# Attention stage: transposed softmax weights evacuated by different engines, with the tensor queue reordered and the evacuation semaphores split per group

A Trainium2 kernel in raw Bass, reviewed for correctness before it was run.

## The reference

~~~python
import jax, jax.numpy as jnp
from jax import lax
import numpy as np
D_MODEL = 1024
BATCH = 1
SEQ = 128
DEPTH = 1
DEC_BATCH = 1
DEC_SEQ = 1024
PAST_LEN = 256
GRID_W = 64
GLA_HEADS = 4
GLA_DV = (D_MODEL // 2) // GLA_HEADS
GLA_DK = GLA_DV // 2
GLA_GATE_RANK = 16
GLA_GATE_NORM = 16.0
GLA_CHUNK = 64
HEAD_DIM = 64
ATT_HEADS = (D_MODEL // 2) // HEAD_DIM
KV_HEADS = ATT_HEADS // 4
Q_BLOCK = 128
ROPE_THETA = 10000.0
ROPE_AXIS_PAIRS = HEAD_DIM // 4
N_EXPERTS = 32
TOP_K = 4
EXPERT_FF = D_MODEL
SWIGLU_LIMIT = 7.0
SWIGLU_ALPHA = 1.702
RMS_EPS = 1e-6
SPLIT_SIZES = (GLA_HEADS * GLA_DK, GLA_HEADS * GLA_DK, GLA_HEADS * GLA_DV, GLA_HEADS * GLA_DV,
               GLA_GATE_RANK, GLA_GATE_RANK,
               ATT_HEADS * HEAD_DIM, KV_HEADS * HEAD_DIM, KV_HEADS * HEAD_DIM)
D_IN = sum(SPLIT_SIZES)
D_MIX = GLA_HEADS * GLA_DV + ATT_HEADS * HEAD_DIM
kernel_name = "hybrid_gla_gqa_moe_diffusion_step"
def rms_norm(x, g):
    xf = x.astype(jnp.float32)
    y = xf * lax.rsqrt(jnp.mean(xf * xf, axis=-1, keepdims=True) + RMS_EPS)
    return (y * g.astype(jnp.float32)).astype(x.dtype)
def axial_rope(n_tok):
    rows = n_tok // GRID_W
    r, col = jnp.meshgrid(jnp.arange(rows), jnp.arange(GRID_W), indexing='ij')
    r = r.reshape(-1).astype(jnp.float32)
    col = col.reshape(-1).astype(jnp.float32)
    inv = 1.0 / (ROPE_THETA ** (jnp.arange(ROPE_AXIS_PAIRS, dtype=jnp.float32) / ROPE_AXIS_PAIRS))
    ang = jnp.concatenate([r[:, None] * inv, col[:, None] * inv], axis=-1)
    return jnp.cos(ang), jnp.sin(ang)
def apply_rope(x, cos, sin):
    xf = x.astype(jnp.float32).reshape(*x.shape[:-1], HEAD_DIM // 2, 2)
    x1, x2 = xf[..., 0], xf[..., 1]
    c = cos[None, :, None, :]
    s = sin[None, :, None, :]
    out = jnp.stack([x1 * c - x2 * s, x1 * s + x2 * c], axis=-1)
    return out.reshape(x.shape).astype(x.dtype)
def gla_chunked(q, k, v, log_a, s0):
    b_, h_, L, _ = q.shape
    n = L // GLA_CHUNK
    def chunks(t):
        return jnp.moveaxis(t.reshape(b_, h_, n, GLA_CHUNK, t.shape[-1]), 2, 0)
    lower = jnp.tril(jnp.ones((GLA_CHUNK, GLA_CHUNK), dtype=bool))[:, :, None]
    def step(S, xs):
        qc, kc, vc, gc = xs
        cum = jnp.cumsum(gc, axis=2)
        o_inter = jnp.einsum('bhik,bhkv->bhiv', qc * jnp.exp(cum), S)
        rel = jnp.exp(jnp.where(lower, cum[:, :, :, None, :] - cum[:, :, None, :, :], -jnp.inf))
        scores = jnp.einsum('bhik,bhjk,bhijk->bhij', qc, kc, rel)
        o_intra = jnp.einsum('bhij,bhjv->bhiv', scores, vc)
        last = cum[:, :, -1:, :]
        S = (jnp.exp(last[:, :, 0, :])[..., None] * S
             + jnp.einsum('bhjk,bhjv->bhkv', kc * jnp.exp(last - cum), vc))
        return S, o_inter + o_intra
    s_fin, o = lax.scan(step, s0, (chunks(q), chunks(k), chunks(v), chunks(log_a)))
    o = jnp.moveaxis(o, 0, 2).reshape(b_, h_, L, v.shape[-1])
    return o, s_fin
def block_attention(q, k, v):
    B, Sq, H, D = q.shape
    kvh = k.shape[2]
    g = H // kvh
    nq = Sq // Q_BLOCK
    qb = jnp.moveaxis(q.reshape(B, nq, Q_BLOCK, kvh, g, D), 1, 0)
    scale = HEAD_DIM ** -0.5
    def one(qblk):
        s = jnp.einsum('bqkgd,bskd->bkgqs', qblk, k, preferred_element_type=jnp.float32) * scale
        p = jax.nn.softmax(s, axis=-1).astype(v.dtype)
        return jnp.einsum('bkgqs,bskd->bqkgd', p, v)
    o = lax.map(one, qb)
    return jnp.moveaxis(o, 0, 1).reshape(B, Sq, H * D)
def token_mixer(h, w_in, w_gate_f, b_gate_f, w_gate_b, b_gate_b, gla_norm, q_norm, k_norm, w_out,
                rope, ctx_k, ctx_v, s0_f, s0_b):
    B, S, _ = h.shape
    proj = h @ w_in
    qa, ka, va, ga, lr_f, lr_b, qb, kb, vb = jnp.split(
        proj, np.cumsum(SPLIT_SIZES)[:-1].tolist(), axis=-1)
    def heads(t, n):
        return t.reshape(B, S, n, -1).transpose(0, 2, 1, 3).astype(jnp.float32)
    qa = heads(qa, GLA_HEADS) * (GLA_DK ** -0.5)
    ka = heads(ka, GLA_HEADS)
    va = heads(va, GLA_HEADS)
    la_f = heads(jax.nn.log_sigmoid((lr_f @ w_gate_f + b_gate_f).astype(jnp.float32)) / GLA_GATE_NORM, GLA_HEADS)
    la_b = heads(jax.nn.log_sigmoid((lr_b @ w_gate_b + b_gate_b).astype(jnp.float32)) / GLA_GATE_NORM, GLA_HEADS)
    o_f, s_f = gla_chunked(qa, ka, va, la_f, s0_f)
    o_r, s_b = gla_chunked(qa[:, :, ::-1], ka[:, :, ::-1], va[:, :, ::-1], la_b[:, :, ::-1], s0_b)
    o_gla = (o_f + o_r[:, :, ::-1]).transpose(0, 2, 1, 3)
    o_gla = rms_norm(o_gla, gla_norm) * jax.nn.silu(ga.reshape(B, S, GLA_HEADS, GLA_DV).astype(jnp.float32))
    o_gla = o_gla.reshape(B, S, GLA_HEADS * GLA_DV).astype(h.dtype)
    qh = rms_norm(qb.reshape(B, S, ATT_HEADS, HEAD_DIM), q_norm)
    kh = rms_norm(kb.reshape(B, S, KV_HEADS, HEAD_DIM), k_norm)
    vh = vb.reshape(B, S, KV_HEADS, HEAD_DIM)
    if rope is None:
        o_att = block_attention(qh, kh, vh)
    else:
        cos, sin = rope
        keys = jnp.concatenate([apply_rope(kh, cos, sin), ctx_k.astype(kh.dtype)], axis=1)
        vals = jnp.concatenate([vh, ctx_v.astype(vh.dtype)], axis=1)
        o_att = block_attention(apply_rope(qh, cos, sin), keys, vals)
    out = jnp.concatenate([o_gla, o_att.astype(h.dtype)], axis=-1) @ w_out
    return out, kh, vh, s_f, s_b
def moe_ffn(h, w_router, b_router, w_gu, b_gu, w_down, b_down):
    B, S, D = h.shape
    tok = h.reshape(-1, D)
    n_tok = tok.shape[0]
    logits = (tok @ w_router + b_router).astype(jnp.float32)
    top_logit, top_e = lax.top_k(logits, TOP_K)
    gate_w = jax.nn.softmax(top_logit, axis=-1)
    flat_e = top_e.reshape(-1)
    order = jnp.argsort(flat_e)
    e_sorted = flat_e[order]
    src = order // TOP_K
    group_sizes = jnp.bincount(flat_e, length=N_EXPERTS).astype(jnp.int32)
    xs = tok[src]
    gu = lax.ragged_dot(xs, w_gu, group_sizes) + b_gu[e_sorted]
    g, u = gu[:, :EXPERT_FF], gu[:, EXPERT_FF:]
    g = jnp.minimum(g, SWIGLU_LIMIT)
    u = jnp.clip(u, -SWIGLU_LIMIT, SWIGLU_LIMIT)
    act = (u + 1) * (g * jax.nn.sigmoid(SWIGLU_ALPHA * g))
    out = lax.ragged_dot(act, w_down, group_sizes) + b_down[e_sorted]
    out = out * gate_w.reshape(-1)[order][:, None].astype(out.dtype)
    y = jax.ops.segment_sum(out, src, num_segments=n_tok)
    return y.reshape(B, S, D)
def trunk_layer(x, cond, w_ada, b_ada, norm_mix, mix_p, norm_ffn, ffn_p, rope, ctx_k, ctx_v, s0_f, s0_b):
    m = (jax.nn.silu(cond) @ w_ada + b_ada)[:, None, :]
    sh1, sc1, g1, sh2, sc2, g2 = jnp.split(m, 6, axis=-1)
    h = rms_norm(x, norm_mix) * (1 + sc1) + sh1
    mo, k_c, v_c, s_f, s_b = token_mixer(h, *mix_p, rope, ctx_k, ctx_v, s0_f, s0_b)
    x = x + g1 * mo
    h = rms_norm(x, norm_ffn) * (1 + sc2) + sh2
    x = x + g2 * moe_ffn(h, *ffn_p)
    return x, k_c, v_c, s_f, s_b
def setup_inputs(seed: int = 0) -> dict:
    key = jax.random.key(seed)
    ks = jax.random.split(key, 32)
    def nrm(k, shape, s):
        return jax.random.normal(k, shape, jnp.float32) * s
    def gain(k, shape):
        return 1.0 + 0.02 * jax.random.normal(k, shape, jnp.float32)
    return {
        'x_prompt': nrm(ks[0], (BATCH, SEQ, D_MODEL), 1.0),
        'x_sample': nrm(ks[1], (DEC_BATCH, DEC_SEQ, D_MODEL), 1.0),
        'c': nrm(ks[2], (DEC_BATCH, D_MODEL), 1.0),
        'cache_k': nrm(ks[3], (DEC_BATCH, DEPTH, PAST_LEN, KV_HEADS, HEAD_DIM), 1.0),
        'cache_v': nrm(ks[4], (DEC_BATCH, DEPTH, PAST_LEN, KV_HEADS, HEAD_DIM), 1.0),
        'state_gla_fwd': nrm(ks[5], (DEC_BATCH, DEPTH, GLA_HEADS, GLA_DK, GLA_DV), 0.5),
        'state_gla_bwd': nrm(ks[6], (DEC_BATCH, DEPTH, GLA_HEADS, GLA_DK, GLA_DV), 0.5),
        'c_ctx': nrm(ks[7], (D_MODEL,), 1.0),
        'w_ada': nrm(ks[8], (DEPTH, D_MODEL, 6 * D_MODEL), D_MODEL ** -0.5),
        'b_ada': nrm(ks[9], (DEPTH, 6 * D_MODEL), 0.02),
        'norm_mix': gain(ks[10], (DEPTH, D_MODEL)),
        'w_in': nrm(ks[11], (DEPTH, D_MODEL, D_IN), D_MODEL ** -0.5),
        'w_gate_f': nrm(ks[12], (DEPTH, GLA_GATE_RANK, GLA_HEADS * GLA_DK), GLA_GATE_RANK ** -0.5),
        'b_gate_f': nrm(ks[13], (DEPTH, GLA_HEADS * GLA_DK), 0.1),
        'w_gate_b': nrm(ks[14], (DEPTH, GLA_GATE_RANK, GLA_HEADS * GLA_DK), GLA_GATE_RANK ** -0.5),
        'b_gate_b': nrm(ks[15], (DEPTH, GLA_HEADS * GLA_DK), 0.1),
        'gla_norm': gain(ks[16], (DEPTH, GLA_DV)),
        'q_norm': gain(ks[17], (DEPTH, HEAD_DIM)),
        'k_norm': gain(ks[18], (DEPTH, HEAD_DIM)),
        'w_out': nrm(ks[19], (DEPTH, D_MIX, D_MODEL), D_MIX ** -0.5),
        'norm_ffn': gain(ks[20], (DEPTH, D_MODEL)),
        'w_router': nrm(ks[21], (DEPTH, D_MODEL, N_EXPERTS), D_MODEL ** -0.5),
        'b_router': nrm(ks[22], (DEPTH, N_EXPERTS), 0.01),
        'w_gu': nrm(ks[23], (DEPTH, N_EXPERTS, D_MODEL, 2 * EXPERT_FF), D_MODEL ** -0.5),
        'b_gu': nrm(ks[24], (DEPTH, N_EXPERTS, 2 * EXPERT_FF), 0.01),
        'w_down': nrm(ks[25], (DEPTH, N_EXPERTS, EXPERT_FF, D_MODEL), EXPERT_FF ** -0.5),
        'b_down': nrm(ks[26], (DEPTH, N_EXPERTS, D_MODEL), 0.01),
        'final_norm': gain(ks[27], (D_MODEL,)),
    }
def reference(x_prompt, x_sample, c, cache_k, cache_v, state_gla_fwd, state_gla_bwd, c_ctx,
              w_ada, b_ada, norm_mix, w_in, w_gate_f, b_gate_f, w_gate_b, b_gate_b, gla_norm,
              q_norm, k_norm, w_out, norm_ffn, w_router, b_router, w_gu, b_gu, w_down, b_down,
              final_norm):
    bp = x_prompt.shape[0]
    zero_state = jnp.zeros((bp, GLA_HEADS, GLA_DK, GLA_DV), jnp.float32)
    cond_ctx = jnp.broadcast_to(c_ctx, (bp, D_MODEL))
    rope = axial_rope(x_sample.shape[1])
    xp, xs = x_prompt, x_sample
    new_k, new_v, new_sf, new_sb = [], [], [], []
    for l in range(DEPTH):
        mix_p = (w_in[l], w_gate_f[l], b_gate_f[l], w_gate_b[l], b_gate_b[l], gla_norm[l],
                 q_norm[l], k_norm[l], w_out[l])
        ffn_p = (w_router[l], b_router[l], w_gu[l], b_gu[l], w_down[l], b_down[l])
        xp, k_l, v_l, sf_l, sb_l = trunk_layer(xp, cond_ctx, w_ada[l], b_ada[l], norm_mix[l], mix_p,
                                               norm_ffn[l], ffn_p, None, None, None,
                                               zero_state, zero_state)
        new_k.append(k_l)
        new_v.append(v_l)
        new_sf.append(sf_l)
        new_sb.append(sb_l)
        xs, _, _, _, _ = trunk_layer(xs, c, w_ada[l], b_ada[l], norm_mix[l], mix_p, norm_ffn[l], ffn_p,
                                     rope, cache_k[:, l], cache_v[:, l],
                                     state_gla_fwd[:, l].astype(jnp.float32),
                                     state_gla_bwd[:, l].astype(jnp.float32))
    y_prompt = rms_norm(xp, final_norm)
    y_sample = rms_norm(xs, final_norm)
    new_cache_k = jnp.stack(new_k, axis=1).astype(x_prompt.dtype)
    new_cache_v = jnp.stack(new_v, axis=1).astype(x_prompt.dtype)
    new_state_gla_fwd = jnp.stack(new_sf, axis=1).astype(x_prompt.dtype)
    new_state_gla_bwd = jnp.stack(new_sb, axis=1).astype(x_prompt.dtype)
    return (y_prompt, y_sample, new_cache_k, new_cache_v, new_state_gla_fwd, new_state_gla_bwd)
_drawn_inputs = setup_inputs
def setup_inputs(seed=0):
    import zlib
    import numpy as np
    out = dict(_drawn_inputs(seed))
    spreads = {}
    factors = {'state_gla_fwd': 44.27,
     'state_gla_bwd': 39.358,
     'gla_norm': 2.672,
     'q_norm': 8.0,
     'k_norm': 2.814,
     'b_gu': 8.0,
     'b_down': 25.321,
     'final_norm': 30.671,
     'cache_k': 8.0,
     'cache_v': 8.0,
     'b_router': 3.139}
    for name, (base, spread) in spreads.items():
        noise = np.random.default_rng([zlib.crc32(name.encode()), seed]).standard_normal(out[name].shape)
        drawn = base * np.exp(spread * noise) if base else spread * noise
        out[name] = __import__('jax').numpy.asarray(drawn.astype(out[name].dtype))
    for name, factor in factors.items():
        out[name] = (out[name] * factor).astype(out[name].dtype)
    return out
~~~

## The kernel before

This version passed the check below.

Parts that the change does not touch are left out, as marked.

~~~python
import concourse.bass as bass
from concourse import mybir
from contextlib import ExitStack, contextmanager
P = 128
class Chain:
    def __init__(self, eng, sem):
        self.eng, self.sem, self.base, self.n = eng, sem, 0, 0
    def start(self, base=0):
        self.base, self.n = base, 0
    def link(self, ins):
        ins.then_inc(self.sem, 1)
        self.n += 1
        self.eng.wait_ge(self.sem, self.base + self.n)
def trunk_kernel(nc, t_in, t_out):
    F32, I32, U32 = mybir.dt.float32, mybir.dt.int32, mybir.dt.uint32
    ALU, ACT, AX = mybir.AluOpType, mybir.ActivationFunctionType, mybir.AxisListType
    ds = bass.ds
    DM = t_in["x_sample"].shape[2]
    KT = DM // P
    NS = t_in["x_sample"].shape[1] // P
    NT = NS + 1
    TOK = NT * P
    DIN = t_in["w_in"].shape[2]
    HD = t_in["q_norm"].shape[1]
    NH, GH, DV = 8, 4, P
    NKV = t_in["cache_k"].shape[3]
    NC = t_in["cache_k"].shape[2] // P
    RANK = t_in["w_gate_f"].shape[1]
    NE = t_in["w_router"].shape[2]
    TOPK = 4
    FF = t_in["w_down"].shape[2]
    EPS = 1e-6
    H = 512
    KEYS = (NS + NC) * P
    C_LR, C_QB, C_KB = 1536, 1568, 2080
    LISTW = TOK
    PADS = P
    UNIT = 64
    CHUNKS = 12
    EARLY = 6
    DELAY = 3
    MAX_UNITS = TOK * TOPK // UNIT + NE
    BF = mybir.dt.bfloat16
    hid = lambda name, shape, dt=F32: nc.dram_tensor(name, shape, dt, kind="Internal").ap()
# ... lines 45 to 60 left out
    with ctx:
        W = 53200
        AR = ctx.enter_context(nc.sbuf_tensor("arena", [P, W], F32))
        PS = ctx.enter_context(nc.psum_tensor("psum", [P, 8 * H], F32))
        sems = {}
        def sem(name):
            if name not in sems:
                sems[name] = nc.alloc_semaphore(name=name)
            return sems[name]
        @contextmanager
        def stage(keep):
# ... lines 72 to 80 left out
            for n in done:
                nc.release_semaphore(sems.pop(n))
# ... lines 83 to 124 left out
        RING_A = [r3(ar(4608 + 4096 * i, 4096), KT) for i in range(4)]
# ... lines 126 to 136 left out
        UX = ar(27008, NT * H).rearrange("p (g u c) -> p g u c", g=NT, u=4)
        ag = [ar(27008 + H * g, H) for g in (0, 1, 8, 2, 7, 3, 6, 4, 5)]
        S0 = r3(ar(31616, H), 4)
        RING_B = [r3(ar(32128 + 4096 * i, 4096), KT) for i in range(2)]
# ... lines 141 to 187 left out
        WG = [ar(at, 2 * P, LR1) for at in (19584, 20992)]
# ... lines 189 to 220 left out
        W_PIECES = ((C_LR, 32 + H), (C_KB, 2 * P), (0, H), (512, H), (1024, H))
        with stage("pads_out gate_w_in") as block:
# ... lines 223 to 260 left out
            def _(act):
# ... lines 262 to 279 left out
                for i in range(2, 4):
                    for k, mods in enumerate((mAc, mA)):
                        act.wait_ge(sem("mod1_summed"), 2 * i + k + 1)
                        nc.scalar.activation(mods[1][:, ADA1[i] * H:(ADA1[i] + 1) * H], bank(6 + k), ACT.Copy).then_inc(sem("shift_kept"), 1)
                act.dma_start(list_d.rearrange("(p a) w -> p (a w)", p=P), t_in["list_pads"].rearrange("(p a) w -> p (a w)", p=P)).then_inc(sem("pads_out"), 16)
                def body(g, b, n, latent):
# ... lines 286 to 293 left out
                    wait(act, sem("lr_transposed"), g)
                    nc.scalar.activation(lrs, bank(3, 32), ACT.Copy).then_inc(sem("lr_staged"), 1)
                    nc.scalar.activation(va[:, ds(g, 1), :], bank(3, P, 32 + P).unsqueeze(1), ACT.Copy).then_inc(sem("va_kept"), 1)
                    nc.scalar.activation(sq[:, H:H + P], bank(3, P, 32), ACT.Square).then_inc(sem("kb_squared"), 1)
                    wait(act, sem("x_transposed"), g + 2)
                    wait(act, sem("proj_ga"), g)
                    nc.scalar.activation(hT[nb], PS[:, 0:DM], ACT.Copy).then_inc(sem("hT_ready"), 1)
                    wait(act, sem("proj_qk"), g + 1)
                    wait(act, sem("qk_transposed"), g)
                    nc.scalar.activation(qks, bank(4), ACT.Copy).then_inc(sem("qk_staged"), 1)
                    wait(act, sem("qk_transposed"), g + 1)
                    nc.scalar.activation(qkT[:, :, ds(g * P, P)], r3(bank(7), 4), ACT.Copy).then_inc(sem("qkT_kept"), 1)
                    wait(act, sem("proj_ga"), g + 1)
                    wait(act, sem("ga_kept"), g)
                    nc.scalar.activation(sg, bank(6), ACT.Sigmoid).then_inc(sem("ga_sig"), 1)
                    wait(act, sem("lr_transposed"), g + 1)
                    nc.scalar.activation(kaT[:, ds(g * P, P)], bank(7, P), ACT.Copy)
                    nc.scalar.activation(lrT[:, ds(g * P, P)], PS[0:32, 7 * H + P:7 * H + 2 * P], ACT.Copy).then_inc(sem("lrT_kept"), 1)
                act.wait_ge(sem("x_transposed"), 1)
                nc.scalar.activation(hT[0], PS[:, 0:DM], ACT.Copy).then_inc(sem("hT_ready"), 1)
                tiles(act, body)
            @block.gpsimd
            def _(pool):
# ... lines 317 to 335 left out
                def body(g, b, n, latent):
# ... lines 337 to 345 left out
                    if latent:
                        wait(pool, sem("qk_weighted"), g * 2 + 2)
                        wait(pool, sem(f"rope_in{b}"), (n if b else n - 1) * 16)
                        S2 = rope[b][:, HD:2 * HD]
                        pairs = lambda ap, o: ap.rearrange("p (h c two) -> p h c two", h=NH + NKV, two=2)[:, :, :, o]
# ... lines 351 to 360 left out
            def _(dve):
# ... lines 362 to 395 left out
                def body(g, b, n, latent):
# ... lines 397 to 405 left out
                    if latent:
                        C2 = rope[b][:, 0:HD]
                        wait(dve, sem("qk_weighted"), g * 2 + 2)
                        wait(dve, sem(f"rope_in{b}"), (n if b else n - 1) * 16)
                        own.link(nc.vector.tensor_tensor(r3(sq, NH + NKV), r3(qw, NH + NKV),
                                                         C2.unsqueeze(1).broadcast_to([P, NH + NKV, HD]), ALU.mult))
# ... lines 412 to 428 left out
            def _(pe):
# ... lines 430 to 456 left out
                def ada_sum(i):
                    pe.wait_ge(sem("part1_kept"), i + 1)
                    for k, c in enumerate((1, 0)):
                        if i:
                            pe.wait_ge(sem("scale_kept" if i <= 2 else "shift_kept"), 2 * (i - 1) % 4 + k + 1)
                        nc.tensor.matmul(bank(6 + k), sel1[:, c:c + 1].broadcast_to([P, P]), parts1[i], start=True, stop=True).then_inc(sem("mod1_summed"), 1)
                ada_part(0)
# ... lines 464 to 468 left out
                def body(g, b, n, latent):
                    wait(pe, sem("hT_ready"), g + 1)
                    wait(pe, sem("qk_scaled"), g)
                    loaded = lambda k: None if latent else pe.wait_ge(sem(f"w_in_in{k}"), 16)
                    loaded(0)
                    project(b, 2, 0, C_QB, H, "proj_qb")
# ... lines 475 to 502 left out
        NADA = 8
        FIRST, SECOND = (0, 1, 8, 2, 7, 3, 6, 4, 5), (0, 5, 4, 6, 3, 7, 2, 8, 1)
        STEPS = tuple((d, g) for f, b in zip(range(1, NS), range(NS, 1, -1)) for d, g in ((0, f), (1, b)))
# ... lines 506 to 513 left out
        with stage("pads_out cache_in") as block:
# ... lines 515 to 562 left out
            def _(act):
# ... lines 564 to 580 left out
                def keep_turned(i):
                    act.wait_ge(sem("kf_turned"), i + 1)
                    act.wait_ge(sem("sums_made"), i)
                    nc.scalar.activation(kTM, bank(2), ACT.Copy).then_inc(sem("kTM_made"), 1)
                def ada_keep(n):
                    act.wait_ge(sem("ada_parted"), n + 1)
                    act.wait_ge(sem("ada_summed"), n)
                    nc.scalar.activation(part, bank(6), ACT.Copy).then_inc(sem("part_kept"), 1)
                def ada_row(n):
                    if n in (4, 5):
                        return
                    act.wait_ge(sem("ada_summed"), n + 1)
                    if n >= 2:
                        act.wait_ge(sem(f"rows_out{n % 2}"), 16 * (n // 2))
                    nc.scalar.activation(mrow2[n % 2], bank(7)[0:2, :], ACT.Copy).then_inc(sem("mod2_ready"), 1)
                def square(s):
                    act.wait_ge(sem("gla_made"), s + 1)
# ... lines 598 to 655 left out
            def _(dve):
# ... lines 657 to 660 left out
                def decay(i):
# ... lines 662 to 672 left out
                    nc.vector.tensor_tensor(to[:, 0], p4[:, 0:2], bc(c_f, P), ALU.subtract)
                    nc.vector.tensor_tensor(to[:, 1], bc(c_b, P), l4[:, 2:4], ALU.subtract)
                    nc.vector.tensor_copy(vecs[:, 0, :, g], last)
                    nc.vector.tensor_copy(vecs[:, 2, 0:2, g], c_f)
# ... lines 677 to 748 left out
            def _(pe):
                pe.wait_ge(sem("gate_w_in"), 64)
                def gates(i):
# ... lines 752 to 757 left out
                    last.then_inc(sem("z_made"), 1)
                def turn(i):
                    g = FIRST[i]
                    pe.wait_ge(sem("kf_made"), i + 1)
# ... lines 762 to 790 left out
                def score(s):
# ... lines 792 to 799 left out
                    last.then_inc(sem("gla_scored"), 1)
                def mix(s):
                    g = SECOND[s]
                    pe.wait_ge(sem("gla_done"), max(s - 1, 0))
# ... lines 804 to 806 left out
                    for q in range(2):
                        out = lambda half: bank(o_bank(s) + half, P, q * P)
                        if s:
                            for u in (q, 2 + q):
# ... lines 811 to 813 left out
                        for half in range(2):
                            h = 2 * q + half
                            for u in (q, 2 + q):
                                last = nc.tensor.matmul(out(half), sc[s % 2][half][:, u * P:(u + 1) * P], v_all[:, g, h * DV:(h + 1) * DV],
                                                        start=(s == 0 and u == q), stop=(u == 2 + q))
                    last.then_inc(sem("gla_made"), 1)
                for i in range(5):
# ... lines 821 to 823 left out
                for i in range(NT):
# ... lines 825 to 828 left out
                    if i == NT - 1:
                        score(0)
                    turn(i)
                    if i < NADA:
                        ada_sum(i)
                    sums(i)
                for s in range(NT):
                    if s + 1 < NT:
                        score(s + 1)
                    if s == 1:
                        pe.wait_ge(sem("added"), NT)
                    mix(s)
        SCALE = float(HD) ** -0.5
        RG = NH // NKV
        PAIRS = NS * RG
        BLOCKS = NS + NC
        T_BANKS, O_BANK = (5, 6), 7
        heads_rows = lambda v: slice(HD * v, HD * v + HD)
        def cycles(eng, cycle):
            for r in range(1, RG):
                cycle(0, r)
            with eng.Fori(1, NS) as t:
                for r in range(RG):
                    cycle(t, r)
            cycle(NS, 0)
            cycle(NS, 1)
        scores_on = lambda t: not isinstance(t, int) or t < NS
        mixes_on = lambda t, r: not isinstance(t, int) or t * RG + r >= 2
        turns_on = lambda t, r: not isinstance(t, int) or t * RG + r <= PAIRS
        closes = lambda t, r, at: r == at and not (isinstance(t, int) and t == 0)
        t_bank = lambda m, i: T_BANKS[(m + i) % 2]
        with stage("pads_out mE_in w_out_in") as block:
            @block.sync
            def _(sp):
                for c in range(2):
                    for i, r in enumerate((2, 4, 3)):
                        sp.dma_start(mE[c][i], spread(mod_d[c, r])).then_inc(sem("mE_in"), 16)
                sp.dma_start(braw, t_in["b_gu"][0]).then_inc(sem("braw_in"), 16)
                for j in range(KT // 2):
                    sp.dma_start(w_out[:, j, :], w_out_v[:, j, :]).then_inc(sem("w_out_in"), 16)
                for v in range(NKV):
                    rows = t_in["w_out"][0, H + v * RG * HD:H + (v + 1) * RG * HD, :].rearrange("(r d) n -> d r n", d=HD)
                    sp.dma_start(w_out[heads_rows(v), KT // 2:KT, :], rows).then_inc(sem("w_out_in"), 16)
                for k, (x0, x1) in enumerate(((0, 4), (4, 6))):
                    if k:
                        sp.wait_ge(sem("bias_part"), 3)
                        sp.dma_start(braw[:, 0:FF], t_in["b_down"][0]).then_inc(sem("braw_in"), 16)
                    for i in range(3):
                        sp.wait_ge(sem("bias_part"), 3 * k + i + 1)
                        sp.dma_start(bias_d[:, x0:x1, i, :], bparts[i][:, 0:(x1 - x0) * H].rearrange("e (x c) -> e x c", x=x1 - x0)).then_inc(sem(f"bias_out{i}"), 16)
# ... lines 879 to 893 left out
                        nc.gpsimd.tensor_copy(qst[:, r * P:(r + 1) * P], qaT[:, r, ds(g * P, P)]).then_inc(sem("q_staged"), 1)
                nc.gpsimd.memset(zeros, 0.0).then_inc(sem("zeroed"), 1)
                q_slices(1, None)
                for k, n in enumerate((2 * FF, FF)):
                    pool.wait_ge(sem("braw_in"), 16 * k + 16)
                    for i in range(3):
                        if i:
                            pool.wait_ge(sem("bias_rest"), 2 * k + i)
                        if k:
                            pool.wait_ge(sem(f"bias_out{i}"), 16)
                        nc.gpsimd.tensor_copy(bparts[i][:, 0:n], braw[:, 0:n]).then_inc(sem("bias_part"), 1)
                        if i < 2:
                            pool.wait_ge(sem("bias_part"), 3 * k + i + 1)
                            nc.gpsimd.tensor_tensor(braw[:, 0:n], braw[:, 0:n], bparts[i][:, 0:n], ALU.subtract).then_inc(sem("bias_rest"), 1)
                with pool.Fori(2, NT) as g:
                    q_slices(g, g * RG - 2 * RG)
            @block.scalar
            def _(act):
                def exps(n, r):
                    for v in range(NKV):
                        at = v * RG + r
                        wait(act, sem("max_made"), n * 2 + v + 1)
                        nc.scalar.activation(pr[r % 2][:, v * KEYS:(v + 1) * KEYS], PS[:, v * KEYS:(v + 1) * KEYS], ACT.Exp,
                                             bias=nmx[:, at:at + 1], scale=SCALE, accum_out=rs[:, at:at + 1]).then_inc(sem("exp_made"), 1)
                act.wait_ge(sem("kcT_made"), 1)
                nc.scalar.activation(kaT[:, TOK:TOK + NC * P], bank(O_BANK, NC * P), ACT.Copy).then_inc(sem("kcT_kept"), 1)
                act.wait_ge(sem("c_shifted"), 1)
                nc.scalar.activation(pr[1][:, 0:NH * P], pr[1][:, 0:NH * P], ACT.Exp, scale=SCALE).then_inc(sem("c_exp"), 1)
                act.wait_ge(sem("c_transposed"), 1)
                nc.scalar.activation(pT[1][:, 0:NH * P], PS[:, T_BANKS[0] * H:(T_BANKS[0] + 2) * H], ACT.Copy).then_inc(sem("c_pT"), 1)
                exps(0, 0)
                act.wait_ge(sem("shares_spread"), 1)
                nc.scalar.activation(share, bank(T_BANKS[0]), ACT.Copy).then_inc(sem("share_kept"), 1)
                def cycle(t, r):
                    n = t * RG + r
                    m, p = n - 1, (r - 1) % 2
                    if turns_on(t, r):
                        for i in range(2):
                            wait(act, sem("p_turned"), m * 5 + i + 1)
                            nc.scalar.activation(pT[p][:, i * KEYS:i * KEYS + H], bank(t_bank(r - 1, i)), ACT.Copy).then_inc(sem("pT_act"), 1)
                    if scores_on(t):
                        exps(n, r)
                    if closes(t, r, 0):
                        wait(act, sem("shares_spread"), t + 1)
                        wait(act, sem("norm_done"), t)
                        nc.scalar.activation(share, bank(T_BANKS[0]), ACT.Copy).then_inc(sem("share_kept"), 1)
                cycles(act, cycle)
            @block.vector
            def _(dve):
                own = Chain(dve, sem("own_d"))
                c_scores = r3(PS[:, T_BANKS[0] * H:(T_BANKS[0] + 2) * H], NH)
                c_weights = r3(pr[1][:, 0:NH * P], NH)
                dve.wait_ge(sem("c_scored"), 1)
                own.link(nc.vector.tensor_reduce(mx, c_scores, AX.X, ALU.max))
                nc.vector.tensor_tensor(c_weights, c_scores, bc(mx, P), ALU.subtract).then_inc(sem("c_shifted"), 1)
                own_l = Chain(dve, sem("own_dl"))
                def peaks(n, r):
                    own_l.start(n * 3)
                    for a in range(3):
                        wait(dve, sem("scored"), n * 3 + a + 1)
                        nc.vector.tensor_reduce(mx3[:, a:a + 1], PS[:, a * H:min((a + 1) * H, KEYS)], AX.X, ALU.max)
                    nc.vector.tensor_reduce(mx2[:, 0:1], PS[:, KEYS:3 * H], AX.X, ALU.max).then_inc(sem("shared_bank_read"), 1)
                    wait(dve, sem("shared_bank_read"), n + 1)
                    own_l.link(nc.vector.tensor_reduce(mx[:, r:r + 1], mx3, AX.X, ALU.max))
                    nc.vector.tensor_scalar(nmx[:, r:r + 1], mx[:, r:r + 1], -SCALE, None, ALU.mult).then_inc(sem("max_made"), 1)
                    own_l.link(nc.vector.tensor_reduce(mx2[:, 1:2], PS[:, 3 * H:2 * KEYS], AX.X, ALU.max))
                    own_l.link(nc.vector.tensor_reduce(mx[:, RG + r:RG + r + 1], mx2, AX.X, ALU.max))
                    nc.vector.tensor_scalar(nmx[:, RG + r:RG + r + 1], mx[:, RG + r:RG + r + 1], -SCALE, None, ALU.mult).then_inc(sem("max_made"), 1)
                def close(g, mixed):
                    wait(dve, sem("mixed"), mixed)
                    wait(dve, sem("share_kept"), g + 1)
                    nc.vector.tensor_tensor(oattT[:, :, ds(g * P, P)], r3(bank(O_BANK), RG), r3(share, RG), ALU.mult).then_inc(sem("norm_done"), 1)
                dve.wait_ge(sem("c_exp"), 1)
                own.link(nc.vector.tensor_reduce(c_sum, c_weights, AX.X, ALU.add))
                nc.vector.reciprocal(c_share, c_sum).then_inc(sem("c_shares"), 1)
                peaks(0, 0)
                dve.wait_ge(sem("c_mixed"), 1)
                dve.wait_ge(sem("share_kept"), 1)
                nc.vector.tensor_tensor(oattT[:, :, 0:P], r3(bank(O_BANK), RG), r3(share, RG), ALU.mult).then_inc(sem("norm_done"), 1)
                def cycle(t, r):
                    n = t * RG + r
                    m, p = n - 1, (r - 1) % 2
                    if turns_on(t, r):
                        q = (r - 1) % RG
                        wait(dve, sem("exp_made"), n * 2)
                        if closes(t, r, 1):
                            wait(dve, sem("shares_spread"), t + 1)
                        nc.vector.reciprocal(rrs[:, q:q + RG + 1:RG], rs[:, q:q + RG + 1:RG]).then_inc(sem("rrs_made"), 1)
                    if scores_on(t):
                        peaks(n, r)
                    if turns_on(t, r):
                        for i in range(2, 5):
                            wait(dve, sem("p_turned"), m * 5 + i + 1)
                            if i < 4:
                                to = pT[p][:, (i - 2) * KEYS + H:(i - 2) * KEYS + 2 * H]
                                nc.vector.tensor_copy(to, bank(t_bank(r - 1, i))).then_inc(sem("pT_dve"), 1)
                            else:
                                to = pT[p].rearrange("p (v k) -> p v k", v=NKV)[:, :, 2 * H:KEYS]
                                nc.vector.tensor_copy(to, r3(bank(t_bank(r - 1, i)), NKV)).then_inc(sem("pT_dve"), 1)
                    if closes(t, r, 1):
                        close(t, n - 1)
                cycles(dve, cycle)
            @block.tensor
            def _(pe):
                pe.wait_ge(sem("cache_in"), 16 * 2 * NC)
                for a in range(NC):
                    last = nc.tensor.transpose(bank(O_BANK, P, a * P), kc[:, a, :], ident)
                last.then_inc(sem("kcT_made"), 1)
                for hh in range(NH):
                    v, r = hh // RG, hh % RG
                    last = nc.tensor.matmul(PS[:, T_BANKS[0] * H + hh * P:T_BANKS[0] * H + (hh + 1) * P], qaT[heads_rows(v), r, 0:P],
                                            kaT[heads_rows(v), 0:P], start=True, stop=True)
                last.then_inc(sem("c_scored"), 1)
                def score(n, r):
                    wait(pe, sem("q_staged"), n + 1)
                    for v, lo, hi_ in ((0, 0, H), (1, 0, H // 2), (1, H // 2, H // 2 + H), (0, H, 2 * H), (1, H // 2 + H, KEYS), (0, 2 * H, KEYS)):
                        if (v, lo) == (0, 2 * H):
                            wait(pe, sem("shared_bank_scored"), n + 1)
                        ins = nc.tensor.matmul(PS[:, v * KEYS + lo:v * KEYS + hi_], qst[heads_rows(v), r * P:(r + 1) * P],
                                               kaT[heads_rows(v), P + lo:P + hi_], start=True, stop=True)
                        if v == 0:
                            ins.then_inc(sem("scored"), 1)
                        elif lo == 0:
                            ins.then_inc(sem("shared_bank_scored"), 1)
                def spread_shares(shares):
                    for r in range(RG):
                        for v in range(NKV):
                            at = v * RG + r
                            last = nc.tensor.matmul(bank(T_BANKS[0])[heads_rows(v), r * P:(r + 1) * P],
# ... lines 1023 to 1030 left out
                pe.wait_ge(sem("c_pT"), 1)
                for v in range(NKV):
                    last = nc.tensor.matmul(bank(O_BANK)[heads_rows(v)], va[:, 0, v * HD:(v + 1) * HD], pT[1][:, v * H:(v + 1) * H], start=True, stop=True)
                last.then_inc(sem("c_mixed"), 1)
                pe.wait_ge(sem("c_shares"), 1)
                spread_shares(c_share)
                def cycle(t, r):
                    n = t * RG + r
                    m, q = n - 1, (r - 2) % RG
                    def turn(i):
                        if not turns_on(t, r):
                            return
                        blocks = ([(i % 2, i // 2 * 4 + k) for k in range(4)] if i < 4 else [(v, 8 + k) for v in range(NKV) for k in range(BLOCKS - 8)])
                        for at, (v, k) in enumerate(blocks):
                            last = nc.tensor.transpose(bank(t_bank(r - 1, i), P, at * P),
                                                       pr[(r - 1) % 2][:, v * KEYS + k * P:v * KEYS + (k + 1) * P], ident)
                        last.then_inc(sem("p_turned"), 1)
                    def mix(k0, k1):
                        if not mixes_on(t, r):
                            return
                        for k in range(k0, k1):
                            for v in range(NKV):
                                last = nc.tensor.matmul(bank(O_BANK)[heads_rows(v), q * P:(q + 1) * P], va[:, 1 + k, v * HD:(v + 1) * HD],
                                                        pT[r % 2][:, v * KEYS + k * P:v * KEYS + (k + 1) * P], start=(k == 0), stop=(k == BLOCKS - 1))
                        if k1 == BLOCKS:
                            last.then_inc(sem("mixed"), 1)
                    early = isinstance(t, int) and t == 0 and r == 1
                    if turns_on(t, r):
                        wait(pe, sem("exp_made"), n * 2 - 1)
                        if not early:
                            wait(pe, sem("pT_dve"), m * 3 - 1)
                        if r == 1:
                            wait(pe, sem("share_kept"), t + 1)
                        turn(0)
                    if scores_on(t):
                        wait(pe, sem("exp_made"), n * 2)
                        score(n, r)
                    if turns_on(t, r):
                        wait(pe, sem("exp_made"), n * 2)
                        if not early:
                            wait(pe, sem("pT_dve"), m * 3)
                        turn(1)
                    if mixes_on(t, r):
                        wait(pe, sem("pT_act"), m * 2)
                        wait(pe, sem("pT_dve"), m * 3)
                        if r == 2:
                            wait(pe, sem("norm_done"), t + 1)
                    mix(0, 3)
                    if turns_on(t, r):
                        wait(pe, sem("pT_act"), m * 2 + 1)
                        turn(2)
                    mix(3, 6)
                    if turns_on(t, r):
                        wait(pe, sem("pT_act"), m * 2 + 2)
                        turn(3)
                    mix(6, 8)
                    if turns_on(t, r):
                        wait(pe, sem("pT_dve"), m * 3 + 1)
                        turn(4)
                    if closes(t, r, 0):
                        wait(pe, sem("rrs_made"), n)
                        wait(pe, sem("pT_dve"), m * 3 + 2)
                        spread_shares(rrs)
                    mix(8, BLOCKS)
                cycles(pe, cycle)
        w_gu_v = t_in["w_gu"][0].rearrange("e (j p) n -> e p j n", p=P)
        w_dn_v = t_in["w_down"][0].rearrange("e (j p) n -> e p j n", p=P)
        def chunk_src(e, c):
            j0 = c % 4 * 2
            if c < 8:
                lo = c // 4 * FF
                return w_gu_v[ds(e, 1), :, j0:j0 + 2, lo:lo + FF].rearrange("o p j n -> (o p) j n")
            return w_dn_v[ds(e, 1), :, j0:j0 + 2, :].rearrange("o p j n -> (o p) j n")
        def raw_chunk(c):
            return r3(raw[c], 2)
        LATE = NT - 1
        def latent_tiles(eng, body):
            body(1)
            with eng.Fori(0, (NT - 3) // 2) as i:
                body(i * 2 + 2, 0)
                body(i * 2 + 3, 1)
            body(LATE)
        with stage(" ".join(f"w_in{c}" for c in range(EARLY))) as block:
# ... lines 1114 to 1132 left out
            def _(act):
                def turned_mix(g, b):
                    wait(act, sem("mix_transposed"), g + 1)
                    if not isinstance(g, int) or g >= 2:
                        wait(act, sem("projected"), g - 1)
                    nc.scalar.activation(mixT[b][:, 0:H], bank(2), ACT.Copy).then_inc(sem("mixT_made"), 1)
                def square(g):
                    wait(act, sem("x1_made"), g + 1)
                    nc.scalar.activation(junkE, x1, ACT.Square, accum_out=ss).then_inc(sem("x1_squared"), 1)
                def h2_hi(g):
                    wait(act, sem("h2_made"), g + 1)
                    wait(act, sem("h2_out"), g * 16)
                    nc.scalar.activation(h2s.rearrange("p (h q c) -> p h q c", h=2, q=2)[:, :, 0, :],
                                         h2.rearrange("p (h c) -> p h c", h=2), ACT.Copy).then_inc(sem("h2_hi_made"), 1)
                def turned_h2(b):
                    wait(act, sem("h2_transposed"), b + 1)
                    wait(act, sem("routed"), b)
                    nc.scalar.activation(h2T, PS[:, 4 * H:6 * H], ACT.Copy).then_inc(sem("h2T_made"), 1)
                def gates_exp(b):
                    wait(act, sem("top_made"), b + 1)
# ... lines 1153 to 1157 left out
                def body(g, b=None):
                    b = g % 2 if b is None else b
                    turned_h2(g - 1)
                    if not isinstance(g, int) or g < LATE:
# ... lines 1162 to 1169 left out
            def _(pool):
# ... lines 1171 to 1189 left out
                def body(g, b=None):
                    b = g % 2 if b is None else b
                    if not isinstance(g, int) or g < LATE:
                        stage_mix(g + 1, 1 - b)
# ... lines 1194 to 1201 left out
            def _(dve):
                own = Chain(dve, sem("own_e"))
                NORM_LINKS, PICK_LINKS, ENTER_LINKS = 1, 7, 5
                def front(g):
                    gate = mE[1 if isinstance(g, int) and g == 0 else 0][0]
                    wait(dve, sem("projected"), g + 1)
                    wait(dve, sem("x1_out"), g * 16)
# ... lines 1209 to 1212 left out
                def norm(g):
                    _, scale, shift = mE[1 if isinstance(g, int) and g == 0 else 0]
                    wait(dve, sem("x1_squared"), g + 1)
                    nc.vector.tensor_scalar(msq, ss, 1.0 / DM, EPS, ALU.mult, ALU.add).then_inc(sem("x1_mean"), 1)
# ... lines 1217 to 1239 left out
                def enter(b):
# ... lines 1241 to 1243 left out
                    own.link(nc.vector.tensor_scalar(gates, exg, gcp, None, ALU.mult))
                    pairs = lambda ap, o: ap.rearrange("p (k h w) -> p k h w", k=TOPK, h=2)[:, :, :, o]
                    own.link(nc.vector.tensor_copy(pairs(ent.bitcast(F32), 1), bc(gates, 2)))
                    nc.vector.tensor_copy(pairs(ent, 0), tokid[:, ds(b * 2, 2)].unsqueeze(1).broadcast_to([P, TOPK, 2]))
# ... lines 1248 to 1258 left out
                def body(g, b=None):
                    entered = not isinstance(g, int) or g >= 2
                    own.start(NORM_LINKS + (g - 1) * (NORM_LINKS + PICK_LINKS) + ((g - 2) * ENTER_LINKS if entered else 0))
                    if entered:
                        enter(g - 2)
# ... lines 1264 to 1281 left out
            def _(pe):
                pe.wait_ge(sem("mE_in"), 16 * 6)
                pe.wait_ge(sem("w_out_in"), 16 * (KT // 2 + NKV))
                def turn_mix(g):
                    wait(pe, sem("mix_staged"), g + 1)
# ... lines 1287 to 1354 left out
        def expert_units_dividing(eng, body):
            def between(e, s1, last):
                with eng.If_lt(eng.to_reg(s1), last):
                    with eng.Fori(s1, last) as j:
# ... lines 1359 to 1374 left out
        B_GATE, B_UP, B_Y, B_ACT, B_X = range(5)
        with stage("") as block:
            @block.sync
            def _(sp):
# ... lines 1379 to 1396 left out
                for g in range(NT):
                    sp.wait_ge(sem("final_made"), g + 1)
                    to = t_out["y_prompt"][0] if g == 0 else t_out["y_sample"][0, (g - 1) * P:g * P, :]
                    sp.dma_start(to, yf[g % 4]).then_inc(sem(f"y_out{g % 4}"), 16)
                for b in range(4):
                    sp.wait_ge(sem(f"y_out{b}"), 16 * len(range(b, NT, 4)))
            @block.gpsimd
            def _(pool):
# ... lines 1405 to 1450 left out
                T = pool.value_load(tstart[0:1, NE:NE + 1], min_val=0, max_val=MAX_UNITS)
# ... lines 1452 to 1463 left out
            def _(act):
# ... lines 1465 to 1468 left out
                def hi(e, c, n):
                    if n is not None:
                        wait(act, sem(f"used{c}"), n)
                    wait(act, sem(f"w_in{c}"), e * 16 + 16)
                    nc.scalar.activation(w_hi[c], raw[c], ACT.Copy).then_inc(sem(f"hi_made{c}"), 1)
                def keep_x(j):
                    wait(act, sem("x_turned"), j + 2)
                    if not opening(j):
                        wait(act, sem("used7"), j)
                    nc.scalar.activation(xT, bank(B_X).bitcast(BF), ACT.Copy).then_inc(sem("xT_made"), 1)
                def act_hi(j):
                    wait(act, sem("act_turned"), j + 1)
                    nc.scalar.activation(aT_hi, bank(B_ACT), ACT.Copy).then_inc(sem("ahi_made"), 1)
                def sigmoid(j):
                    wait(act, sem("g_made"), j + 1)
# ... lines 1484 to 1486 left out
                def result(j):
                    wait(act, sem("used11"), j + 1)
                    wait(act, sem("taken"), j * 2 + 2 * (DELAY + 1))
                    nc.scalar.activation(yo, bank(B_Y), ACT.Copy, scale=held[:, 2 * DELAY + 1:2 * DELAY + 2]).then_inc(sem("y_made"), 1)
                act.wait_ge(sem("rows_cleared"), 2)
                bias_gu(0)
# ... lines 1493 to 1496 left out
                def body(e, j, first, n):
# ... lines 1498 to 1509 left out
                    if opening(j):
                        act.wait_ge(sem("x_turned"), 3)
                        act.wait_ge(sem("used7"), 1)
                        nc.scalar.activation(xT, bank(B_X).bitcast(BF), ACT.Copy).then_inc(sem("xT_made"), 1)
                    else:
                        keep_x(j + 1)
# ... lines 1516 to 1545 left out
                T = act.value_load(tstart[0:1, NE:NE + 1], min_val=0, max_val=MAX_UNITS)
# ... lines 1547 to 1552 left out
            def _(dve):
                own = Chain(dve, sem("own_f"))
                LINKS = 1
# ... lines 1556 to 1603 left out
                T = dve.value_load(tstart[0:1, NE:NE + 1], min_val=0, max_val=MAX_UNITS)
# ... lines 1605 to 1626 left out
            def _(pe):
# ... lines 1628 to 1681 left out
                T = pe.value_load(tstart[0:1, NE:NE + 1], min_val=0, max_val=MAX_UNITS)
# ... lines 1683 to 1709 left out
_INS = ["x_prompt", "x_sample", "c", "cache_k", "cache_v", "state_gla_fwd", "state_gla_bwd", "c_ctx", "w_ada", "b_ada",
        "norm_mix", "w_in", "w_gate_f", "b_gate_f", "w_gate_b", "b_gate_b", "gla_norm", "q_norm", "k_norm", "w_out",
        "norm_ffn", "w_router", "b_router", "w_gu", "b_gu", "w_down", "b_down", "final_norm"]
_OUTS = [("y_prompt", (1, 128, 1024)), ("y_sample", (1, 1024, 1024)), ("new_k", (1, 1, 128, 2, 64)),
         ("new_v", (1, 1, 128, 2, 64)), ("new_sf", (1, 1, 4, 64, 128)), ("new_sb", (1, 1, 4, 64, 128))]
def kernel(**inputs):
# ... lines 1716 to 1722 left out
    for n, a in arrays.items():
        given[f"in_{n}"] = a
        t_in[n] = nc.dram_tensor(f"in_{n}", a.shape, mybir.dt.from_np(a.dtype), kind="ExternalInput").ap()
    for n, shape in _OUTS:
        t_out[n] = nc.dram_tensor(f"out_{n}", shape, mybir.dt.float32, kind="ExternalOutput").ap()
# ... lines 1728 to 1731 left out
~~~

## The change

The attention stage pipelines three query-head pairs: scoring pair n, transposing the softmax weights of pair n-1, and mixing values for pair n-2. The change moves more of the PSUM evacuation of transposed weights from the Vector engine to the Scalar engine. It gives each of the five transpose groups its own semaphore, and it issues all transposes ahead of one unbroken run of value matmuls. The copy of the spread softmax shares moves between the two exponentials of a cycle, so the tensor queue gets its bank back sooner.

~~~diff
--- before.py
+++ after.py
@@ -856,8 +856,9 @@
         mixes_on = lambda t, r: not isinstance(t, int) or t * RG + r >= 2
         turns_on = lambda t, r: not isinstance(t, int) or t * RG + r <= PAIRS
         closes = lambda t, r, at: r == at and not (isinstance(t, int) and t == 0)
         t_bank = lambda m, i: T_BANKS[(m + i) % 2]
+        turned_to = lambda p, i: pT[p][:, i % 2 * KEYS + i // 2 * H:i % 2 * KEYS + i // 2 * H + H]
         with stage("pads_out mE_in w_out_in") as block:
             @block.sync
             def _(sp):
                 for c in range(2):
@@ -908,11 +909,13 @@
                 with pool.Fori(2, NT) as g:
                     q_slices(g, g * RG - 2 * RG)
             @block.scalar
             def _(act):
-                def exps(n, r):
+                def exps(n, r, between=None):
                     for v in range(NKV):
                         at = v * RG + r
+                        if v and between:
+                            between()
                         wait(act, sem("max_made"), n * 2 + v + 1)
                         nc.scalar.activation(pr[r % 2][:, v * KEYS:(v + 1) * KEYS], PS[:, v * KEYS:(v + 1) * KEYS], ACT.Exp,
                                              bias=nmx[:, at:at + 1], scale=SCALE, accum_out=rs[:, at:at + 1]).then_inc(sem("exp_made"), 1)
                 act.wait_ge(sem("kcT_made"), 1)
@@ -927,17 +930,19 @@
                 def cycle(t, r):
                     n = t * RG + r
                     m, p = n - 1, (r - 1) % 2
                     if turns_on(t, r):
-                        for i in range(2):
+                        for i in range(4 if r == 0 else 3):
                             wait(act, sem("p_turned"), m * 5 + i + 1)
-                            nc.scalar.activation(pT[p][:, i * KEYS:i * KEYS + H], bank(t_bank(r - 1, i)), ACT.Copy).then_inc(sem("pT_act"), 1)
-                    if scores_on(t):
-                        exps(n, r)
-                    if closes(t, r, 0):
+                            nc.scalar.activation(turned_to(p, i), bank(t_bank(r - 1, i)), ACT.Copy).then_inc(sem(f"pT_kept{i}"), 1)
+                    def keep_shares():
                         wait(act, sem("shares_spread"), t + 1)
                         wait(act, sem("norm_done"), t)
                         nc.scalar.activation(share, bank(T_BANKS[0]), ACT.Copy).then_inc(sem("share_kept"), 1)
+                    if scores_on(t):
+                        exps(n, r, keep_shares if closes(t, r, 0) else None)
+                    elif closes(t, r, 0):
+                        keep_shares()
                 cycles(act, cycle)
             @block.vector
             def _(dve):
                 own = Chain(dve, sem("own_d"))
@@ -981,16 +986,14 @@
                         nc.vector.reciprocal(rrs[:, q:q + RG + 1:RG], rs[:, q:q + RG + 1:RG]).then_inc(sem("rrs_made"), 1)
                     if scores_on(t):
                         peaks(n, r)
                     if turns_on(t, r):
-                        for i in range(2, 5):
-                            wait(dve, sem("p_turned"), m * 5 + i + 1)
-                            if i < 4:
-                                to = pT[p][:, (i - 2) * KEYS + H:(i - 2) * KEYS + 2 * H]
-                                nc.vector.tensor_copy(to, bank(t_bank(r - 1, i))).then_inc(sem("pT_dve"), 1)
-                            else:
-                                to = pT[p].rearrange("p (v k) -> p v k", v=NKV)[:, :, 2 * H:KEYS]
-                                nc.vector.tensor_copy(to, r3(bank(t_bank(r - 1, i)), NKV)).then_inc(sem("pT_dve"), 1)
+                        if r != 0:
+                            wait(dve, sem("p_turned"), m * 5 + 4)
+                            nc.vector.tensor_copy(turned_to(p, 3), bank(t_bank(r - 1, 3))).then_inc(sem("pT_kept3"), 1)
+                        wait(dve, sem("p_turned"), m * 5 + 5)
+                        to = pT[p].rearrange("p (v k) -> p v k", v=NKV)[:, :, 2 * H:KEYS]
+                        nc.vector.tensor_copy(to, r3(bank(t_bank(r - 1, 4)), NKV)).then_inc(sem("pT_kept4"), 1)
                     if closes(t, r, 1):
                         close(t, n - 1)
                 cycles(dve, cycle)
             @block.tensor
@@ -1057,42 +1060,33 @@
                     early = isinstance(t, int) and t == 0 and r == 1
                     if turns_on(t, r):
                         wait(pe, sem("exp_made"), n * 2 - 1)
                         if not early:
-                            wait(pe, sem("pT_dve"), m * 3 - 1)
+                            wait(pe, sem("pT_kept3"), m)
                         if r == 1:
                             wait(pe, sem("share_kept"), t + 1)
                         turn(0)
+                        wait(pe, sem("exp_made"), n * 2)
+                        if not early:
+                            wait(pe, sem("pT_kept4"), m)
+                        turn(1)
                     if scores_on(t):
                         wait(pe, sem("exp_made"), n * 2)
                         score(n, r)
                     if turns_on(t, r):
-                        wait(pe, sem("exp_made"), n * 2)
-                        if not early:
-                            wait(pe, sem("pT_dve"), m * 3)
-                        turn(1)
-                    if mixes_on(t, r):
-                        wait(pe, sem("pT_act"), m * 2)
-                        wait(pe, sem("pT_dve"), m * 3)
-                        if r == 2:
-                            wait(pe, sem("norm_done"), t + 1)
-                    mix(0, 3)
-                    if turns_on(t, r):
-                        wait(pe, sem("pT_act"), m * 2 + 1)
-                        turn(2)
-                    mix(3, 6)
-                    if turns_on(t, r):
-                        wait(pe, sem("pT_act"), m * 2 + 2)
-                        turn(3)
-                    mix(6, 8)
-                    if turns_on(t, r):
-                        wait(pe, sem("pT_dve"), m * 3 + 1)
-                        turn(4)
+                        for i in range(2, 5):
+                            wait(pe, sem(f"pT_kept{i - 2}"), m + 1)
+                            turn(i)
+                    elif mixes_on(t, r):
+                        wait(pe, sem("pT_kept3"), m)
+                        wait(pe, sem("pT_kept4"), m)
                     if closes(t, r, 0):
                         wait(pe, sem("rrs_made"), n)
-                        wait(pe, sem("pT_dve"), m * 3 + 2)
+                        wait(pe, sem("pT_kept3"), m + 1)
                         spread_shares(rrs)
-                    mix(8, BLOCKS)
+                    if mixes_on(t, r) and r == 2:
+                        wait(pe, sem("norm_done"), t + 1)
+                    mix(0, BLOCKS)
                 cycles(pe, cycle)
         w_gu_v = t_in["w_gu"][0].rearrange("e (j p) n -> e p j n", p=P)
         w_dn_v = t_in["w_down"][0].rearrange("e (j p) n -> e p j n", p=P)
         def chunk_src(e, c):
~~~

## The check

The check is the build for the chip, then a run in the instruction-level simulator with its race detector on. The run must end, and the outputs must be finite and agree with the reference within bounds. The ways it can end:

A. it passes
B. a data race: two accesses to the same memory (SBUF, PSUM or DRAM) that nothing orders, a PSUM bank conflict among them
C. a semaphore race: a wait that different increments can meet, or an increment or clear that is not ordered with a wait and can change what the wait sees
D. deadlock or hang: instructions wait on each other for ever, whether the build finds the cycle, the simulator stops, or the run times out
E. NaN or inf turns up in an output or on the way
F. wrong values: finite, but they differ from the reference by more than the check allows
G. a read of memory that was never written or still holds another tile's data, or an access out of bounds
H. the build refuses the kernel: no space, an operand or instruction that the hardware rules do not allow, or a check of the builder such as low-precision accumulation
I. the chip stops the program with an error

## The review, before the run

Sizes: NS=8, RG=4, KEYS=1280, BLOCKS=10, PAIRS=32. Cycles run n=1..33 with m=n-1. Turns run for n=1..32, scores for n<=31 and mixes for n>=2.

**Increments against waits.** In each of the 32 turning cycles, Scalar increments `pT_kept0..2` once and Vector increments `pT_kept4` once. `pT_kept3` is incremented once, by Scalar when r==0 (`range(4 if r == 0 else 3)`) and by Vector under `if r != 0`. After pair m each stands at m+1. The tensor waits are `pT_kept3 >= m` and `pT_kept4 >= m` for the previous pair, and `pT_kept{i-2} >= m+1` and, before `spread_shares`, `pT_kept3 >= m+1` for this one. In cycle (8,1), m=32 and both `elif` waits ask for 32, which is reached. `p_turned` still counts five per pair. Vector's waits m*5+4 and m*5+5 match groups 3 and 4.

**`pT_kept3` with two producers.** This deserves the least trust. Increment m+1 follows turn(3) of pair m. Turn(0) of that pair already waited for `pT_kept3 >= m`, and `p_turned` carries that order to whichever engine copies next. Consecutive increments are therefore ordered in both the r=3 to r=0 and r=0 to r=1 handovers, and no wait can be met by the wrong one.

**Transpose banks 5 and 6.** Five groups alternate two banks, so group 0 reuses the bank of the previous pair's group 3, and group 1 that of its group 4. Those are the two waits before turn(0) and turn(1). Groups 2, 3 and 4 reuse the banks of 0, 1 and 2, which matches `pT_kept{i - 2}`. At n=1 the waits are skipped, but `share_kept >= 1` covers bank 5 and the earlier `c_pT` wait covers bank 6. For r=0 the group banks are 6,5,6,5,6. `spread_shares` overwrites bank 5 after `pT_kept3 >= m+1`, and the next turn(0) on bank 5 waits for `share_kept >= t+1`. Scalar and Vector may evacuate at the same time, but from different banks.

**`pT` reads and reuse.** Mix n reads pair n-2. Its groups 0-2 were waited for by turns 2-4 in cycle n-1, and groups 3 and 4 at the head of cycle n or in the `elif`. The buffer is rewritten in cycle n+1 only after `p_turned` from turns queued behind the mix. `turned_to` gives offsets 0, 1280, 512 and 1792, the same as before.

**`pr` and scores.** turn(1) reads the v=1 half and has its own `exp_made >= 2n`. Scalar rewrites that `pr` buffer a cycle later, after a `p_turned` count that follows turn(4). Score banks are still freed by `exp_made >= 2n`.

**Deadlock.** Scalar waits for group 2 before `exps(n)`. Turn(2) needs the score of n, itself waiting on the previous exponentials and `q_staged`, plus `pT_kept0`, and what the tensor queue waits for before turns 0 and 1: `pT_kept3 >= m`, `pT_kept4 >= m` and, at r==1, `share_kept >= t+1`. `keep_shares` sits before the second exponential and needs `shares_spread`. That needs turns 2-4, `pT_kept3` from Scalar's earlier copies, and `rrs_made >= n`, which Vector posts before `peaks(n, r)`. None needs the second exponential of cycle n. `norm_done >= t` comes from cycle (t-1,1), or at t=1 from the multiply before the cycles. In cycle (8,0), without scores, the `elif` still runs the copy.

**Output bank 7.** `norm_done >= t+1` still precedes the mix at r==2. Vector's `close` waits for `mixed >= n-1`, which this cycle's mix reaches. Each v half starts its own accumulation in separate quadrants, the per-quadrant rule of the Trainium skill's PSUM page, as before.

**Values.** Only the copying engine changes; every region is filled before being read. Three more semaphores is a small increase. The main residual risk is an omitted line still waiting on `pT_act` or `pT_dve`. The query staging call counts score pairs, so it would naturally wait on scores.

Chances: A 0.89, B 0.03, C 0.025, D 0.03, E 0.003, F 0.01, G 0.004, H 0.006, I 0.002.

Forecast: A

## The result

The version passed the check. It also gave the right result on a Trainium2 chip.

## Which parts matter

Each of these was run through the same check:

- the change without its part at lines 931 to 940 (from `for i in range(2):`) of the kernel before: deadlocked ("DeadlockException: Deadlock detected! / simulate(): machine quiescent with 53 timeline(s) still parked — deadlock: /   core 0 I-2633: parked on SemWait { wait: SyncWait { sync_type: semaphore, id: 225, ant_name: Some("scored"), wait_mode: sem_ge_reg, wait_value: None, wait_reg: Some("Pool_tmp_2630") }, receive_overhead_ns: 8 }")
- the change without its part at lines 985 to 992 (from `for i in range(2, 5):`) of the kernel before: failed with a data race ("PsumBankConflict: PSUM bank conflict (core 0): DVE READ(psum) and the earlier PE WRITE(psum) both use PSUM bank 5, partitions 0-31, and nothing orders them: the earlier instruction is PE instruction #1135 and engine DVE is only synchronized with PE instructions through #1127. Two engines may not access one 2048-byte PSUM bank within the same 32-partition quadrant at the same time, reads included and whether or not their bytes overlap (here partitions 0-127 on PE and 0-127 on DVE): the bank is one single-ported RAM per partition and the hardware does not ")
- the change without its part at lines 1065 to 1094 (from `if scores_on(t):`) of the kernel before: deadlocked ("DeadlockException: Deadlock detected! / simulate(): machine quiescent with 53 timeline(s) still parked — deadlock: /   core 0 I-2633: parked on SemWait { wait: SyncWait { sync_type: semaphore, id: 225, ant_name: Some("scored"), wait_mode: sem_ge_reg, wait_value: None, wait_reg: Some("Pool_tmp_2630") }, receive_overhead_ns: 8 }")

## Why

Let n be the cycle, m = n-1 the pair being turned, and n-2 the pair being mixed.

**Transpose banks 5 and 6.** Five groups alternate over two banks. Group 0 takes the bank of the previous pair's group 3, and group 1 takes that of group 4. The tensor queue therefore waits `pT_kept3` to reach m before `turn(0)` and `pT_kept4` to reach m before `turn(1)`. Groups 2 to 4 wait for the copies of groups 0 to 2 through `wait(pe, sem(f"pT_kept{i - 2}"), m + 1)`. Each of these waits covers the copy that raises the named semaphore; a second engine that also reads the group is not covered by it.

The run with the old Vector loop shows this. There Vector still copied group 2, but `turn(4)` waited only for Scalar's copy of it. The tool reports a DVE read against a PE write on bank 5. In that version nothing raises `pT_kept3` at r=1, so the tensor queue cannot reach `turn(0)` of n=2, and the conflict belongs to n=1. There groups 0, 2 and 4 use bank 5. Of these the old loop reads 2 and 4, and only group 2 can be overwritten. The gap from #1127 to #1135 also equals the four transposes of `turn(3)` plus the four of `turn(4)`, if the numbering counts no waits between them.

**Names and counts.** At n=1, `turn(2)` comes after `score(n, r)` in the tensor queue. With the old Scalar part, that queue waits there for `pT_kept0`, and Scalar's earlier copy raises `pT_act` instead. No increment is left to meet the wait.

With the old tensor part the roles swap. `turn(2)` waits for `pT_act` to reach 1, and Scalar's copies of the turned groups raise only `pT_kept` names. Both runs deadlock. The reported Pool wait on `scored` is further down the chain: Pool stages queries behind score counts that stop growing.

In the full change `pT_kept0`, `pT_kept1`, `pT_kept2` and `pT_kept4` each rise once per turning cycle. So does `pT_kept3`: from Scalar at r=0 (`range(4 if r == 0 else 3)`) and from Vector under `if r != 0`. A mismatch in these two conditions would lose or double an increment (not run). A single Vector count with the old factor of three would also fail, because Vector now makes one or two copies per cycle (not run).

**Two producers of `pT_kept3`.** The copy of pair m starts after `p_turned` for its group 3. The tensor queue issues that group after waiting for `pT_kept3 >= m`. The increments are thus ordered across the handovers.

**`turn(1)` ahead of the score.** It reads the second half of `pr`, so it waits for `exp_made` at 2n. The weaker 2n-1 that serves `turn(0)` would leave that half unordered (not run).

**`pT` reuse.** A buffer read by `mix(0, BLOCKS)` is rewritten only after transposes queued behind that mix. The Trainium skill's tensor engine page says matmuls complete in program order, so a later `p_turned` implies that the mix is done.

**Moved `keep_shares`.** It waits for `shares_spread`, which needs `rrs_made` and `pT_kept3`. At r=0 Vector raises `rrs_made` before `peaks`, and Scalar has already copied group 3. Neither needs Scalar's second exponential of that cycle.

The runs do not test this move alone, nor the `elif` waits in cycle (8,1), nor whether the change is faster.

## On a chip

This version also gave the right result on a Trainium2 chip. The Trainium skill's PSUM page says the hardware neither arbitrates nor stalls on a bank collision, so one good run would not by itself prove the order; the argument rests on the semaphore waits in the code.

## The review in hindsight

The forecast of A was right. The deciding step was pairing each transpose group with the group whose bank it reuses: "group 0 reuses the bank of the previous pair's group 3, and group 1 that of its group 4", and then checking that groups 2 to 4 wait for 0 to 2. The data race in the run with the old Vector loop comes from a second reader of group 2, which the wait paired with that group does not cover.

The review also picked `pT_kept3`, with its two producers, as the place of least trust. It closed the doubt through `p_turned` and the wait before `turn(0)` rather than by counting alone.

Its residual risk, an omitted line still waiting on `pT_act` or `pT_dve`, is closed by the pass, since such a wait for a count above zero could not be met. Its guess that query staging waits on scores is borne out by the deadlock reports, where Pool is parked on `scored`. The evidence shows no real flaw in the argument.

## What to carry to other kernels

When the draining of PSUM moves from one engine to another, list for each bank the next writer and every reader, and check that the writer's wait covers all of those readers. One leftover reader gave a bank conflict here although every wait the writer had passed was truly met. When semaphores are renamed or split, move producers and consumers together and count each name over the first, wrap and last trips; a wait on a name that no one raised deadlocked two of the runs.
